# A change to a kernel

A Trainium2 kernel in raw Bass for eight cores. Each change is traced through the code before it is run; then its result is given, and at the end why.

## The inputs

From the reference program:

~~~python
D_MODEL = 2048
BATCH = 1
SEQ = 16384
DEPTH = 1
MIX_WIDTH = D_MODEL
A_HEAD_DIM = 128
A_WIDTH = MIX_WIDTH // 2
A_HEADS = A_WIDTH // A_HEAD_DIM
A_PATTERNS = ((128, 1), (512, 4), (2048, 16))
B_HEAD_DIM = 64
B_WIDTH = MIX_WIDTH - A_WIDTH
B_HEADS = B_WIDTH // B_HEAD_DIM
B_KV_HEADS = 2
B_GROUP = B_HEADS // B_KV_HEADS
B_KV_WIDTH = B_KV_HEADS * B_HEAD_DIM
B_WINDOW = 128
IN_WIDTH = 3 * A_WIDTH + B_WIDTH + 2 * B_KV_WIDTH
FF_MULTIPLE = 256
D_FF = ((8 * D_MODEL + 3 * FF_MULTIPLE - 1) // (3 * FF_MULTIPLE)) * FF_MULTIPLE
BLOCK = 128
ROPE_THETA = 10000.0
ALPHA = (2 * DEPTH) ** 0.25
BETA = (8 * DEPTH) ** -0.25
LN_EPS = 1e-5
RMS_EPS = 1e-6
kernel_name = "hymba_dilated_sinkswa_deepnorm_swiglu"
def setup_inputs(seed: int = 0) -> dict:
    key = jax.random.key(seed)
    ks = jax.random.split(key, 14)
    f32 = jnp.float32
    x = jax.random.normal(ks[0], (BATCH, SEQ, D_MODEL), f32)
    col_scale = jnp.asarray(np.concatenate([
        np.ones(2 * A_WIDTH, np.float32), np.full(A_WIDTH, BETA, np.float32),
        np.ones(B_WIDTH + B_KV_WIDTH, np.float32), np.full(B_KV_WIDTH, BETA, np.float32)]))
    w_in = jax.random.normal(ks[1], (DEPTH, D_MODEL, IN_WIDTH), f32) * (D_MODEL ** -0.5) * col_scale
    b_in = 0.02 * jax.random.normal(ks[2], (DEPTH, IN_WIDTH), f32)
    sinks = 0.5 * jax.random.normal(ks[3], (DEPTH, B_HEADS), f32)
    g_mix_a = 1.0 + 0.02 * jax.random.normal(ks[4], (DEPTH, A_WIDTH), f32)
    g_mix_b = 1.0 + 0.02 * jax.random.normal(ks[5], (DEPTH, B_WIDTH), f32)
    w_out = jax.random.normal(ks[6], (DEPTH, MIX_WIDTH, D_MODEL), f32) * (MIX_WIDTH ** -0.5) * BETA
    ln1_g = 1.0 + 0.02 * jax.random.normal(ks[7], (DEPTH, D_MODEL), f32)
    ln1_b = 0.02 * jax.random.normal(ks[8], (DEPTH, D_MODEL), f32)
    w_up = jax.random.normal(ks[9], (DEPTH, D_MODEL, 2 * D_FF), f32) * (D_MODEL ** -0.5) * BETA
    w_down = jax.random.normal(ks[10], (DEPTH, D_FF, D_MODEL), f32) * (D_FF ** -0.5) * BETA
    ln2_g = 1.0 + 0.02 * jax.random.normal(ks[11], (DEPTH, D_MODEL), f32)
    ln2_b = 0.02 * jax.random.normal(ks[12], (DEPTH, D_MODEL), f32)
    return {"x": x, "w_in": w_in, "b_in": b_in, "sinks": sinks, "g_mix_a": g_mix_a,
            "g_mix_b": g_mix_b, "w_out": w_out, "ln1_g": ln1_g, "ln1_b": ln1_b,
            "w_up": w_up, "w_down": w_down, "ln2_g": ln2_g, "ln2_b": ln2_b}
~~~

## The kernel

This version passes the check below. Parts that the changes do not touch are left out, as marked.

~~~python
import math
from contextlib import ExitStack
import numpy as np
import concourse.bass as bass
import concourse.mybir as mybir
from concourse.bass_utils import run_bass_kernel_spmd
F32 = mybir.dt.float32
BF16 = mybir.dt.bfloat16
AF = mybir.ActivationFunctionType
ALU = mybir.AluOpType
NCORES = 8
S = 16384
# ... lines 13 to 21 left out
TS = 512
NT = TOK // TS
ROW = 1024
HALO = 66
class Prog:
    def __init__(self, eng):
        self.eng = eng
        self.passed = {}
    def wait_ge(self, sem, value):
        if value > self.passed.get(sem, 0):
            self.passed[sem] = value
            self.eng.wait_ge(sem, value)
def projection_tiles():
    out = [("k0", i, tt) for tt in range(4) for i in range(8)]
    out += [("v0", g, m) for g in range(2) for m in range(16)]
    out += [("kh", 0, 0), ("vh", 0, 0)]
    out += [("kb", 0, tt) for tt in range(4)] + [("vb", 0, tt) for tt in range(4)]
    out += [("q", j, tt) for j in range(8) for tt in range(4)]
    out += [("v1", g, m) for g in range(2) for m in range(16)]
    out += [("k1", i, tt) for i in range(8) for tt in range(4)]
    return out
TILES = projection_tiles()
NO = {t: n for n, t in enumerate(TILES)}
TURNED = ("k0", "kh", "kb", "q", "k1")
VALUES = ("v0", "v1")
def running(kinds):
    out, c = [], 0
    for t in TILES:
        c += t[0] in kinds
        out.append(c)
    return out
# ... lines 53 to 58 stand in the diff
    if kind == "k0":
        return a, 1
    if kind in ("kh", "kb"):
        return 3, 2
    if kind in ("vh", "vb"):
        return 4, 2
    if kind == "q":
        return Q_SLOT[a]
    if kind == "k1":
        return K_SLOT[a]
    return (7 + a, 2 - a) if a < 2 else (a % 2, 5 + a // 2)
TOGETHER = (8, 9, 10, 11)
def bank_of(n):
    return 3 + n - 8 if n in TOGETHER else n % 2 if n < 168 else 1 - n % 2
def before_of(n):
    if n in TOGETHER:
        return -1
    return n - 6 if n in (12, 13) else n - 2 if n < 168 else 167
LEAD, STEPS_B = 25, 64
ATT_B = [0] * 104
for si_ in range(STEPS_B):
    ATT_B[LEAD + (si_ + 1) * (95 - LEAD) // STEPS_B - 1] += 1
FIRST_B = [sum(ATT_B[:k]) for k in range(105)]
def step_b(si):
    return si // 32, (si % 32) // 2, si % 2 == 0
SQ_B = [172 + j for j in range(8)]
SQ_A = [180 + j for j in range(8)]
SUM_A = [186 + j // 3 for j in range(8)]
# ... lines 87 to 97 left out
def build(debug=False):
# ... lines 99 to 125 left out
    with stack:
        ARENA_EL = 106400
        arena = stack.enter_context(nc.sbuf_tensor("arena", [128, ARENA_EL], BF16))
        PB = [stack.enter_context(nc.psum_tensor("pb%d" % i, [128, 512], F32)) for i in range(7)]
        PT = stack.enter_context(nc.psum_tensor("pt", [128, 1024], BF16))
        banks = [PB[i][:, :] for i in range(7)] + [PT[:, :].bitcast(F32)]
        def sem(name):
            return stack.enter_context(nc.semaphore(name))
        def sems(name, n):
            return [sem("%s%d" % (name, i)) for i in range(n)]
        def at(o, n, dty):
            nel = n * (2 if dty == F32 else 1)
            assert o + nel <= ARENA_EL, (o, nel)
            v = arena[:, o:o + nel]
            return v.bitcast(F32) if dty == F32 else v
        cur = {"o": 0}
        def take(n, dty):
            ap = at(cur["o"], n, dty)
            cur["o"] = (cur["o"] + n * (2 if dty == F32 else 1) + 15) // 16 * 16
            return ap
        def ring(n, dty, count):
            return [take(n, dty) for i in range(count)]
        cst = take(4 * 128, BF16)
        IDENT, PERMA, PERMB, ONES = (cst[:, i * 128:(i + 1) * 128] for i in range(4))
        binb = take(NCH_IN, F32)
        gmix = take(KC, F32)
        lnp = take(4 * KC, F32).rearrange("p (a b) -> p a b", a=4)
        lnp_flat = lnp.rearrange("p a b -> p (a b)")
        esink = take(8, F32)
        h_base = cur["o"]
        cur["o"] += 2560
# ... lines 157 to 162 stand in the diff
        ropeA = ring(1024, F32, 4)
        o_w = cur["o"]
        wsl = ring(KC * 128, BF16, 5)
        t1 = ring(512, F32, 2)
        t2 = take(512, F32)
        o_bva = cur["o"]
        bva = take(1024, F32)
        kbh = take(128, BF16)
        vbh = take(128, BF16)
        yro = ring(512, BF16, 4)
        o_h = cur["o"]
        xh = [[take(KC * 256, BF16) for i in range(2)] for t_ in range(4)]
        wsl += [at(o_rb + i * 2048, 2048, BF16) for i in range(4)]
        vw_rb = at(o_rb, KC * 512, BF16)
        vw_x3 = at(o_rb + 8192 + 3 * KC * 512, KC * 512, BF16)
        vw_w = at(o_w, KC * 512, BF16)
        spill_k = [at(o_rb + 8192 + 2 * KC * 512 + i * 512, 512, BF16) for i in range(16)]
        spill_v = [at(o_w + i * 512, 512, BF16) for i in range(12)]
        spill_o = [at(o_h + 4096 + i * 512, 512, BF16) for i in range(8)]
        halo_x = at(o_h, 4 * KC * 512, BF16).rearrange("p (t k c) -> p t k c", t=4, k=KC)
        cur["o"] = o_h
        kTB = take(TOK, BF16)
        vTB = take(TOK, BF16)
        cur["o"] += 4096
        q4 = []
        for g in range(2):
            q4.append(take(4 * TOK, BF16))
            cur["o"] += 640 if g == 0 else 0
# ... lines 191 to 201 left out
        k1 = [take(17 * 128, BF16), at(o_bva, 17 * 128, BF16)]
        maskA = at(o_w + 2 * KC * 128, 12 * 512, BF16)
        qa = [at(h_base + i * 512, 512, BF16) for i in range(2)]
        rs_first = [vblk[0][:, i * 1024:(i + 1) * 1024].bitcast(F32) for i in range(2)]
        psum = [[at(h_base + 1024 + (3 * i + j) * 512, 512, BF16) for j in range(3)] for i in range(2)]
        cur["o"] = h_base + FC * ROW
# ... lines 208 to 213 left out
        acc = [[at(o_r8 + (2 * h + i) * ROW, TS, F32) for i in range(2)] for h in range(2)]
# ... lines 215 to 221 left out
        rq = accb + [at(o_ab + 1024 + 10240 + i * TS, TS, BF16) for i in range(2)]
        sq4 = sq + zb
        tmp1 = at(o_ab, TS, F32)
        o_w2 = cur["o"]
        w2 = ring(FC * 128, BF16, 2) + [at(o_wk, FC * 128, BF16)]
        mc = [[at(o_w2 + FC * 128 + (2 * h + i) * ROW, TS, F32) for i in range(2)] for h in range(2)]
        o_x = cur["o"]
        zacc = at(o_x - 3072, TS, F32)
        zcast = [at(o_x - 2048 + i * TS, TS, BF16) for i in range(2)]
        xt = [ring(TS, BF16, KC) for t in range(2)]
        zr = ring(TS, F32, KC)
        zx = [at(o_x + i * ROW, TS, F32) for i in range(KC)]
        sq1 = take(TS, F32)
        za = zr + [at(h_base + i * ROW, TS, F32) for i in range(4)]
        hrow = [at(h_base + (f + 12) % FC * ROW, 2 * TS, BF16) for f in range(FC)]
        yt_o = (h_base + 4 * ROW, o_w2)
        yt = [[at(o + c * TS, TS, BF16) for c in range(KC)] for o in yt_o]
        wo = [at(h_base + (12 + 2 * n) * ROW, KC * 128, BF16) for n in range(KC)]
        wv = [at(h_base + (20 + 4 * i) * ROW, KC * 256, BF16) for i in range(2)]
        o_z = o_x + 2 * KC * TS
        a11, a12, a21, a22 = (at(o_x + i * 4096, 4096, BF16) for i in range(4))
        s1, s2, s5 = (at(o_z + i * ROW, 4096, BF16) for i in (12, 8, 4))
        s6, s7 = a21, a12
        u1, u6 = (at(o_sg + i * ROW, 1024, BF16) for i in range(2))
        u3, u4, u7 = (at(o_xr + i * ROW, 1024, BF16) for i in range(3))
        c22 = [at(o_r8 + i * ROW, TS, F32) for i in range(2)]
        m2s, c11 = (at(o_r8 + i * ROW, TS, F32) for i in (2, 3))
        g21 = xr[3]
        zrow = [at(h_base + i * ROW, TS, F32) for i in range(12)]
        w_in, xh_in, xo_in = sems("w_in", 9), [sems("xh_in%d_" % t, 2) for t in range(4)], sems("xo_in", 4)
        ropeA_in, ropeB_in = sems("ropeA_in", 4), sems("ropeB_in", 4)
        cst_in, binb_in, bva_in, small_in = sem("cst_in"), sem("binb_in"), sem("bva_in"), sem("small_in")
        vx3_in, vrb_in, vww_in = sem("vx3_in"), sem("vrb_in"), sem("vww_in")
        maskA_in, maskB_in = sem("maskA_in"), sem("maskB_in")
        k0_out, v0_out, o_out = sems("k0_out", 4), sems("v0_out", 3), sems("o_out", 2)
        ysB_out, yro_out = sems("ysB_out", 2), sems("yro_out", 4)
        kT_in, v_in = sems("kT_in", 2), sems("v_in", 2)
        y_in, wo_in, xr_in = sems("y_in", 4), sems("wo_in", 4), sems("xr_in", 4)
# ... lines 260 to 266 stand in the diff
        q_full, q_dve, k1_set = sem("q_full"), sem("q_dve"), sem("k1_set")
        sa_full, sa_exp, sa_mask, pv_full = sem("sa_full"), sem("sa_exp"), sem("sa_mask"), sem("pv_full")
        la_inv, ya_set = sem("la_inv"), sem("ya_set")
        qa_set, ps_set, l_full = sem("qa_set"), sem("ps_set"), sem("l_full")
        sqa_set, ss_full, rt_set, sc_set = (sem(n) for n in ("sqa_set", "ss_full", "rt_set", "sc_set"))
        o_full, z_set, st_set, st_full = (sem(n) for n in ("o_full", "z_set", "st_set", "st_full"))
        zs_set, zs_full = sem("zs_set"), sem("zs_full")
        fin_dve, fin_act, ln1_dve, x_set = (sem(n) for n in ("fin_dve", "fin_act", "ln1_dve", "x_set"))
        m_full, copy_set, comb_set, us_set = (sem(n) for n in ("m_full", "copy_set", "comb_set", "us_set"))
        xs_dve, xs_pool, gate_set, h_set = (sem(n) for n in ("xs_dve", "xs_pool", "gate_set", "h_set"))
        dn_full, r_set, zz_set, zsq_set, acc_set = (sem(n) for n in ("dn_full", "r_set", "zz_set", "zsq_set", "acc_set"))
        cast_set, tot_full, ln2_dve, ln2_act, ln2_pool, mc_set = (
            sem(n) for n in ("cast_set", "tot_full", "ln2_dve", "ln2_act", "ln2_pool", "mc_set"))
        pe, act, dve, pool, sp = Prog(nc.tensor), Prog(nc.scalar), Prog(nc.vector), Prog(nc.gpsimd), Prog(nc.sync)
        scale_a, scale_b = 1.0 / math.sqrt(128.0), 1.0 / math.sqrt(64.0)
        def x_cols(half, tt, kc, lo, hi):
            if half == 0:
                return xh[tt][kc // 8][:, (kc % 8) * 512 + lo:(kc % 8) * 512 + hi]
            return xo[tt][:, kc * 512 + lo:kc * 512 + hi]
        def by_block(t, tt):
            return t.rearrange("p (b c i) -> p c b i", b=16, c=4)[:, tt, :, :]
        def by4(t):
            return t.rearrange("p (m a) -> p a m", a=4)
        def like(ap, dst):
            return ap if len(dst.shape) == 2 else ap.rearrange("p (a b) -> p a b", a=dst.shape[1])
        def turned_to(n):
            kind, a, b = TILES[n]
            if kind == "k0":
                return spill_k[(8 * b + a) % 16]
            if kind == "k1":
                return spill_o[(4 * a + b) % 8]
            if kind == "kh":
                return kbh
            if kind == "kb":
# ... lines 301 to 303 left out
        sB = [banks[3], banks[4], banks[7]]
        sA, QA = [banks[3], banks[4], banks[7]], [banks[0], banks[2]]
        OA, LA = [banks[5], banks[1]], banks[6]
        def turn_bank(n):
            return banks[2] if n < 168 else banks[6]
        def segments(u):
            r, i = u // 6, u % 6
            h, k = r // 4, r % 4
            kt = kT[h % 2]
            own, halo, blk = kt[:, TOK:2 * TOK], kt[:, 0:TOK], k1[h % 2]
            p2 = lambda j: own[:, 512 * k + 128 * j:512 * k + 128 * j + 128] if j >= 0 else halo[:, 512 * k + 384:512 * k + 512]
            p3 = lambda t, a: by4(t[:, 512 * k:512 * k + 512])[:, a, :]
            p1 = lambda b: blk[:, 128 * (b + 1):128 * (b + 2)]
            if i == 0:
                return [(p2(-1), 33 + k, 0, 128, ("c", 0)), (p2(0), 17 + 4 * k, 128, 256, ("c", 0)),
                        (p2(1), 17 + 4 * k + 1, 384, 128, ("c", 128))]
            if i == 1:
                return [(p2(1), 17 + 4 * k + 1, 0, 128, ("c", 256)), (p2(2), 17 + 4 * k + 2, 128, 256, ("c", 256)),
                        (p2(3), 17 + 4 * k + 3, 384, 128, ("c", 384))]
            if i in (2, 3):
                v0 = (37 if i == 2 else 53) + 4 * k
                return [(p3(halo if i == 2 else own, a), v0 + a, 128 * a, 128, ("a", a)) for a in range(4)]
            b0 = 0 if i == 4 else 8
            segs = [(p1(b0 - 1), b0, 0, 32, ("c", 32 * b0))]
            segs += [(p1(b), b + 1, 32 + 64 * (b - b0), 64, ("c", 32 * b)) for b in range(b0, b0 + 7)]
            return segs + [(p1(b0 + 7), b0 + 8, 480, 32, ("c", 32 * (b0 + 7)))]
        def query_view(t, where, n):
            return by4(t)[:, where[1], :] if where[0] == "a" else t[:, where[1]:where[1] + n]
# ... lines 332 to 347 stand in the diff
            before = before_of(n)
            if n == 169:
                pe.wait_ge(q_dve, 3)
            elif before >= 0 and TILES[before][0] in VALUES:
# ... lines 352 to 358 stand in the diff
                    pe.wait_ge(vrb_in if a else vx3_in, 16)
                    w = vw_rb if a else vw_x3
                else:
                    pe.wait_ge(vrb_in if a else vww_in, 32 if a else 16)
                    pe.wait_ge(xo_in[tt], 16)
                    w = vw_rb if a else vw_w
                for kc in range(KC):
                    ins = nc.tensor.matmul(pb, x_cols(half, tt, kc, s0, s0 + 128), w[:, kc * 512:(kc + 1) * 512],
                                           start=(kc == 0), stop=(kc == KC - 1))
                ins.then_inc(acc_full, 1)
            else:
                s, load = slot_of(kind, a)
                w = wsl[s]
                pe.wait_ge(w_in[s], 16 * load)
                for kc in range(KC):
                    if kind in ("kh", "vh"):
                        o, x = pb[:, 0:128].rearrange("p (a b) -> p a b", a=4), halo_x[:, :, kc, 480:512]
# ... lines 376 to 384 stand in the diff
                        o, x = pb, x_cols(1, b, kc, 0, 512)
                    ins = nc.tensor.matmul(o, w[:, kc * 128:(kc + 1) * 128], x, start=(kc == 0), stop=(kc == KC - 1))
                ins.then_inc(acc_full, 1)
            if after_turn:
                pe_turn(n - 1)
        def pe_tiles_together():
            for half in range(2):
                pe.wait_ge(xh_in[1][half], 16)
                for n in TOGETHER:
                    kind, a, b = TILES[n]
                    s, load = slot_of(kind, a)
                    if half == 0:
                        pe.wait_ge(w_in[s], 16 * load)
                    for kc in range(8 * half, 8 * half + 8):
                        ins = nc.tensor.matmul(banks[bank_of(n)], wsl[s][:, kc * 128:(kc + 1) * 128],
# ... lines 400 to 409 stand in the diff
                if i:
                    pe.wait_ge(vt_copied, i)
                for j in range(min(8, 17 - 8 * i)):
                    b = 8 * i + j - 1
                    src = vbh if b < 0 else vTB[:, 128 * b:128 * b + 128]
                    ins = nc.tensor.transpose(PT[:, j * 128:(j + 1) * 128], src, IDENT)
                ins.then_inc(vt_full, 1)
        def pe_score_b(si):
            g, qb, prev = step_b(si)
            kb = qb - 1 if prev else qb
            qv = q4[g].rearrange("p (a w) -> p a w", w=512)
            pe.wait_ge(rope_dve, 3 * TURN_NO[NO["q", 4 * g + 3, 3]])
            pe.wait_ge(vt_copied, 3)
            for e in range(2):
                s = 2 * si + e
                lo, hi = 64 * e, 64 * e + 64
                kk = kbh[lo:hi, :] if kb < 0 else kTB[lo:hi, 128 * kb:128 * kb + 128]
                if s >= 3:
                    pe.wait_ge(sb_exp, s - 2)
                nc.tensor.matmul(sB[s % 3].rearrange("p (a w) -> p a w", w=32), kk, qv[lo:hi, :, 32 * qb:32 * qb + 32],
                                 start=True, stop=True).then_inc(sb_full, 1)
        def pe_value_b(si):
            g, qb, prev = step_b(si)
            kb = qb - 1 if prev else qb
            pe.wait_ge(sb_mask, 2 * si + 2)
            if prev and si >= 2:
                pe.wait_ge(lb_sum, si // 2)
                pe.wait_ge(yb_set, si // 2)
            for e in range(2):
                v0 = (kb + 1) * 128 + 64 * e
# ... lines 440 to 445 left out
        def pe_query(r, lo, hi):
            h, k = r // 4, r % 4
            s, load = slot_of("qa", h)
            if lo == 0:
                pe.wait_ge(w_in[s], 16 * load)
                if r == 0:
                    pe.wait_ge(acc_act, ACT_NO[166])
                elif r == 1:
                    pe.wait_ge(rope_dve, 3 * TURN_NO[167] - 1)
                else:
                    pe.wait_ge(q_dve, 4 * (r - 2) + 3)
                    if r == 2:
                        pe.wait_ge(acc_act, ACT_NO[169])
            for kc in range(lo, hi):
                ins = nc.tensor.matmul(QA[r % 2], wsl[s][:, kc * 128:(kc + 1) * 128], x_cols(1, k, kc, 0, 512),
                                       start=(kc == 0), stop=(kc == KC - 1))
# ... lines 462 to 482 left out
        def pe_value_a(u):
            r, i = u // 6, u % 6
            h = r // 4
            ob, p_ = OA[r % 2], pba[i]
# ... lines 487 to 490 left out
            elif i == 0 and r == 1:
                pe.wait_ge(acc_act, ACT_NO[169])
# ... lines 493 to 496 left out
            for j, (keys, vi, o, n, where) in enumerate(segs):
                ins = nc.tensor.matmul(query_view(ob, where, n), v_[:, vi * 128:(vi + 1) * 128], p_[:, o:o + n],
                                       start=(i == 0 and j == 0), stop=(i == 5 and j == len(segs) - 1), skip_group_check=True)
            ins.then_inc(pv_full, 1)
        def pe_sums_a(r):
# ... lines 502 to 504 left out
            else:
                pe.wait_ge(rope_dve, 3 * TURN_NO[169])
# ... lines 507 to 560 left out
        def pe_out_part(t, n, lo, hi, begins, ends):
# ... lines 562 to 572 left out
            for kc in range(lo, hi):
                ins = nc.tensor.matmul(out_bank(k), wo[n][:, kc * 128:(kc + 1) * 128], yt[t % 2][kc],
                                       start=(begins and kc == lo), stop=(ends and kc == hi - 1))
            if ends:
                ins.then_inc(o_full, 1)
        def pe_up(g, j):
# ... lines 579 to 616 left out
            for kc in range(8):
                ins = nc.tensor.matmul(pb, w[:, kc * 128:(kc + 1) * 128], x[:, kc * TS:(kc + 1) * TS],
                                       start=(j < 4 and kc == 0), stop=(j > 2 and kc == 7), skip_group_check=True)
# ... lines 620 to 645 left out
        def pe_program():
            for n in range(HALO):
                if n == TOGETHER[0]:
                    pe_tiles_together()
                elif n not in TOGETHER:
# ... lines 651 to 662 left out
            pe_turn(167)
            pe_tile(168)
            pe_tile(169)
            pe_turn(169)
# ... lines 667 to 706 left out
                            if t + 1 < NT and SQ_STEP[g][j] == n - 1:
                                pe_square_sum(t + 1, 8 * (1 - g) + j)
            for f in range(FC):
                for j in range(7):
                    pe_up(f, j)
                    if f == 0 and j == 0:
                        pe_stats(62)
                        pe_stats(63)
            for i in range(32):
                pe_down(0, i, i // 2, i % 2, 0, FC)
            for f in range(FC):
                for j in range(7):
                    pe_up(FC + f, j)
                    if f < 2 and j == 0:
                        pe_totals(f)
            for i, (n, h) in enumerate(TAIL):
                if i == 29:
                    pe_down(1, i, n, h, 0, 24)
                    pe_totals(2)
                    pe_down(1, i, n, h, 24, FC)
                else:
                    pe_down(1, i, n, h, 0, FC)
            pe_totals(3)
        def act_evict(n):
            kind, a, b = TILES[n]
            ch = {"k0": 8 + a, "k1": 8 + a, "q": 16 + a, "kh": 24, "kb": 24, "vh": 25, "vb": 25}[kind]
            w = 128 if kind in ("kh", "vh") else 512
            src = banks[bank_of(n)][:, 0:w]
# ... lines 735 to 749 stand in the diff
                act.wait_ge(sb_full, s + 1)
                if si >= 2:
                    act.wait_ge(ob_full, si - 1)
                nc.scalar.activation(out=pb4[s % 4], in_=sB[s % 3], func=AF.Exp, scale=scale_b).then_inc(sb_exp, 1)
        def act_inverse_b(b):
            l_ = lsb4[b % 2]
            act.wait_ge(lb_sum, b + 1)
            nc.scalar.activation(out=l_, in_=l_, func=AF.Ln).then_inc(lb_inv, 1)
            act.wait_ge(lb_inv, 2 * b + 1)
            nc.scalar.activation(out=l_, in_=l_, func=AF.Exp, scale=-1.0).then_inc(lb_inv, 1)
        def act_exp_a(u):
            r, i = u // 6, u % 6
            act.wait_ge(sa_full, u + 1)
            if u < 6:
                act.wait_ge(ob_full, 64)
                act.wait_ge(yb_set, 32)
            else:
                act.wait_ge(pv_full, u - 5)
                act.wait_ge(ps_set, 3 * (r - 1) + i // 2 + 1)
            nc.scalar.activation(out=pba[i], in_=sA[u % 3], func=AF.Exp, scale=scale_a).then_inc(sa_exp, 1)
        def act_query_a(r):
            act.wait_ge(q_dve, 4 * r + 4)
            if r >= 2:
                act.wait_ge(sa_full, 6 * (r - 2) + 4)
            nc.scalar.copy(out=qa[r % 2].rearrange("p (a m) -> p a m", a=4), in_=by4(qr[r % 3])).then_inc(qa_set, 1)
        def act_inverse_a(r):
            l_ = lsb[r % 2]
            act.wait_ge(l_full, r + 1)
# ... lines 778 to 782 left out
        def act_square(t, j):
            c = CH_ORDER[j]
            if t == 0:
                dst = kT[0][:, 512 * (j % 8):512 * (j % 8) + 512]
# ... lines 787 to 793 left out
            else:
                dst = rq[j % 4]
# ... lines 796 to 800 left out
            nc.scalar.activation(out=dst, in_=yt[t % 2][c], func=AF.Square).then_inc(sqa_set, 1)
# ... lines 802 to 844 left out
        def act_up_copy(g, i):
            src, dst = ((banks[0], c22[g % 2]), (banks[1], m2s), (banks[2], c11))[i]
# ... lines 847 to 858 left out
            nc.scalar.copy(out=dst, in_=src).then_inc(copy_set, 1)
# ... lines 860 to 932 left out
        def act_program():
# ... lines 934 to 937 left out
            act_evict(NO["kh", 0, 0])
            act_evict(NO["vh", 0, 0])
            for k in range(104):
                if TILES[HALO + k][0] not in VALUES:
# ... lines 942 to 1004 left out
                    act_finish(4 + f, sq1)
                act_up_copy(FC + f, 1)
                act_up_copy(FC + f, 2)
                act_silu(FC + f, 0)
                act_silu(FC + f, 1)
                if 1 <= f <= 32:
                    act_ln2(f - 1)
            for i, (n, h) in enumerate(TAIL):
                if i < 29:
                    act_residual(32 + i)
                if i == 29:
                    for j in range(29, 32):
                        act_residual(32 + j)
                    act_finish(6, tmp1)
                act_sum_squares(1, 32 + i, n, h)
                if i == 29:
                    act_tail_copies(0)
                    for m in range(6):
                        act_tail(0, m)
                if i == 30:
                    for m in range(6, 13):
                        act_tail(0, m)
            for m in range(13, 16):
                act_tail(0, m)
            act_finish(7, tmp1)
            act_tail_copies(1)
            for m in range(16):
                act_tail(1, m)
        def dve_turn(n):
# ... lines 1034 to 1040 stand in the diff
            elif kind in ("kb", "q"):
                tab = ropeB[b]
                dve.wait_ge(ropeB_in[b], 16)
            else:
                tab = ropeA[b]
                dve.wait_ge(ropeA_in[b], 16 if kind == "k0" else 32)
            if n >= 168:
# ... lines 1048 to 1054 stand in the diff
                c = 8 * b + a
                dve.wait_ge(k0_out[c // 4 % 4], 64 * (c // 16))
            elif kind == "k1":
                c = 32 + 4 * a + b
                dve.wait_ge(o_out[c // 4 % 2], 64 * (c // 8))
            dst = turned_to(n)
            dve.wait_ge(rope_dve, 3 * r + 2)
            nc.vector.tensor_tensor(out=dst, in0=like(a_, dst), in1=like(b_, dst), op=ALU.add).then_inc(rope_dve, 1)
        def dve_value(n):
            kind, g, m = TILES[n]
            c = 16 * g + m
            if kind == "v0":
                dst = spill_v[c % 12]
                dve.wait_ge(v0_out[c // 4 % 3], 64 * (c // 12))
            else:
                dst = spill_o[c % 8]
                dve.wait_ge(o_out[c // 4 % 2], 64 * (c // 8))
            dve.wait_ge(bva_in, 16)
            dve.wait_ge(acc_full, n + 1)
            nc.vector.tensor_tensor(out=dst, in0=banks[bank_of(n)], in1=bva[:, g * 512:(g + 1) * 512],
                                    op=ALU.add).then_inc(acc_val, 1)
        def dve_mask_b(si):
            g, qb, prev = step_b(si)
            mi = (2 if qb == 0 else 1) if prev else 0
            dve.wait_ge(maskB_in, 16)
            for e in range(2):
                s = 2 * si + e
                dve.wait_ge(sb_exp, s + 1)
# ... lines 1083 to 1097 left out
        def dve_query(r, part):
            h, k = r // 4, r % 4
            cs, sn = ropeA[k][:, 0:512], ropeA[k][:, 512:1024]
            a_, b_, qb_ = t1[r % 2], t2, QA[r % 2]
            bias = binb[:, h:h + 1]
            if part == 0:
# ... lines 1104 to 1107 left out
                dve.wait_ge(rope_dve, 3 * TURN_NO[169 if r else 167])
                nc.vector.scalar_tensor_tensor(out=a_, in0=qb_, scalar=bias, in1=cs, op0=ALU.add,
                                               op1=ALU.mult).then_inc(q_dve, 1)
                nc.vector.scalar_tensor_tensor(out=b_[0:64, :], in0=qb_[64:128, :], scalar=bias[64:128], in1=sn[64:128, :],
                                               op0=ALU.add, op1=ALU.mult).then_inc(q_dve, 1)
            elif part == 1:
                nc.vector.scalar_tensor_tensor(out=b_[64:128, :], in0=qb_[0:64, :], scalar=bias[0:64], in1=sn[0:64, :],
                                               op0=ALU.add, op1=ALU.mult).then_inc(q_dve, 1)
            else:
# ... lines 1117 to 1121 left out
                nc.vector.tensor_tensor(out=qr[r % 3], in0=a_, in1=b_, op=ALU.subtract).then_inc(q_dve, 1)
        def dve_turn_k(h, c):
# ... lines 1124 to 1129 left out
            if c == 0:
                nc.vector.tensor_copy(out=k1[h % 2][:, 0:128].rearrange("p (c i) -> p c i", c=4),
                                      in_=src[:, 0:TOK].rearrange("p (c w) -> p c w", c=4)[:, :, 480:512]).then_inc(k1_set, 1)
            nc.vector.tensor_copy(out=k1[h % 2][:, 128:].rearrange("p (b c i) -> p c b i", b=16, c=4)[:, c, :, :],
# ... lines 1134 to 1220 left out
        def dve_weights(g, i):
            b11, b12, b21, b22 = (up_block(g, b) for b in range(4))
            dst, x, y, op, product = ((u1, b11, b22, ALU.add, 1), (u6, b11, b12, ALU.add, 4), (u7, b21, b22, ALU.add, 5),
# ... lines 1224 to 1240 left out
            nc.vector.tensor_tensor(out=dst, in0=x, in1=y, op=op).then_inc(us_set, 1)
# ... lines 1242 to 1244 left out
        def dve_x_sum(p, i, q):
            dst, x, y, op = (v if e == 3 else v[:, q * 1024:(q + 1) * 1024] for e, v in enumerate(x_sum(i)))
# ... lines 1247 to 1254 left out
            nc.vector.tensor_tensor(out=dst, in0=x, in1=y, op=op).then_inc(xs_dve, 1)
# ... lines 1256 to 1277 left out
            p, h = c // 2, c % 2
            i = [30, 31, 28, 31][c]
            dve.wait_ge(acc_set, acc_no(32 * p + i))
            if c:
                dve.wait_ge(tot_full, c)
            else:
                dve.wait_ge(ss_full, 64)
            if c == 3:
                dve.wait_ge(fin_dve, 14)
            for j in range(2):
                nc.vector.tensor_copy(out=accb[j], in_=acc[h][j]).then_inc(cast_set, 1)
        def dve_ln2(m):
            h, n = m // 16, m % 16
            mu, vr = stat_banks(h)
            z = wk[m % 4]
            dve.wait_ge(fin_act, 3 * (4 + h) + 3)
            dve.wait_ge(wk_in[m % 4], 16 * (8 + m // 4 + 1))
            nc.vector.tensor_tensor(out=z, in0=z, in1=mu, op=ALU.subtract).then_inc(ln2_dve, 1)
            dve.wait_ge(ln2_dve, 2 * m + 1)
            nc.vector.tensor_tensor(out=z, in0=z, in1=vr, op=ALU.mult).then_inc(ln2_dve, 1)
        def dve_tail(h, n):
            if n % 3 == 2:
                return
            mu, vr = stat_banks(h)
            z, k = zz_of(1, n, h), 64 + 2 * (11 * h + n - n // 3)
            dve.wait_ge(mc_set, 2 * h + 2)
            nc.vector.tensor_tensor(out=z, in0=z, in1=mu, op=ALU.subtract).then_inc(ln2_dve, 1)
            dve.wait_ge(ln2_dve, k + 1)
# ... lines 1306 to 1313 stand in the diff
                if TILES[n][0] in VALUES:
# ... lines 1315 to 1321 stand in the diff
                if k == 11:
                    for i in range(3):
                        w = min(8, 17 - 8 * i) * 128
                        dve.wait_ge(vt_full, i + 1)
                        nc.vector.tensor_copy(out=vnat[:, i * 1024:i * 1024 + w], in_=PT[:, 0:w]).then_inc(vt_copied, 1)
                for si in range(FIRST_B[k], FIRST_B[k + 1]):
                    if si and si % 2 == 0:
                        dve_sums_b(si // 2 - 1)
                    dve_mask_b(si)
                    if si and si % 2 == 0:
                        dve_finish_b(si // 2 - 1)
                if FIRST_B[k + 1] == STEPS_B and ATT_B[k]:
                    dve_sums_b(31)
                    dve_finish_b(31)
            dve_turn(167)
            for part in range(3):
                dve_query(0, part)
            for c in range(4):
                dve_turn_k(0, c)
            dve_turn(168)
            dve_turn(169)
            for u in range(200):
                r, i = u // 6, u % 6
                h, k = r // 4, r % 4
                if u < 192:
                    dve_mask_a(u)
                    if k >= 2 and i in (0, 2) and h + 1 < 8:
                        dve_turn_k(h + 1, 2 * (k - 2) + i // 2)
# ... lines 1350 to 1424 left out
                    dve_finish(6, tmp1)
                dve_down(32 + i, i, n, h)
                if i == 28:
                    dve_cast(2)
                if i == 29:
                    for m in range(6):
                        dve_tail(0, m)
                if i == 30:
                    for m in range(6, 13):
                        dve_tail(0, m)
            dve_cast(3)
            for m in range(13, 16):
                dve_tail(0, m)
            dve_finish(7, tmp1)
            for m in range(16):
                dve_tail(1, m)
        def pool_w(ch, s):
            nc.gpsimd.dma_start(out=wsl[s], in_=win_d[ch]).then_inc(w_in[s], 16)
        def pool_y(t, lo, hi):
            dst = at(yt_o[t % 2] + lo * TS, (hi - lo) * TS, BF16).rearrange("p (c w) -> p c w", w=TS)
            nc.gpsimd.dma_start(out=dst, in_=ys_d[lo:hi, :, t * TS:(t + 1) * TS].rearrange("c p w -> p c w")).then_inc(y_in[2 * (t % 2) + (lo == 0)], 16)
        def pool_xh(tt, i):
            nc.gpsimd.dma_start(out=xh[tt][i], in_=xT_d[0, tt, :, i * KC * 256:(i + 1) * KC * 256]).then_inc(xh_in[tt][i], 16)
        def pool_rope_a(half, tt):
            nc.gpsimd.dma_start(out=ropeA[tt], in_=ropeA_d[half, tt]).then_inc(ropeA_in[tt], 16)
        def pool_xo(tt):
            nc.gpsimd.dma_start(out=xo[tt], in_=xT_d[1, tt]).then_inc(xo_in[tt], 16)
        def pool_sums_a(r, j):
# ... lines 1453 to 1459 stand in the diff
            if j == 1:
                pair, dst = two.rearrange("p (t a m) -> p t a m", t=2, a=4), by4(dst)
            else:
                w = 128 if j == 0 else 32
                pair, dst = two.rearrange("p (n t w) -> p t n w", t=2, w=w), dst.rearrange("p (n w) -> p n w", w=w)
            nc.gpsimd.tensor_tensor(out=dst, in0=pair[:, 0, :, :], in1=pair[:, 1, :, :], op=ALU.add).then_inc(ps_set, 1)
        WK_ALL = [16 * c for c in (22, 22, 21, 21)]
        def pool_x_sum(i, q):
            dst, x, y, op = x_sum(i)
            v = slice(q * 1024, (q + 1) * 1024)
            pool.wait_ge(x_set, 32)
            pool.wait_ge(ln1_dve, 64 if i == 0 else 72)
            if i == 2:
                pool.wait_ge(xs_pool, 4)
            nc.gpsimd.tensor_tensor(out=dst[:, v], in0=x[:, v], in1=y[:, v], op=op).then_inc(xs_pool, 1)
        def pool_z_sum(t, n):
            k = 16 * t + n
            pool.wait_ge(z_set, k + 1)
            if n == 1:
                pool.wait_ge(zs_set, 16 * t)
            else:
                pool.wait_ge(zs_set, k - 1)
            if n == 15 and t >= 2:
                pool.wait_ge(zs_full, t - 1)
            first = z_of(t, 0) if n == 1 else zacc
            nc.gpsimd.tensor_tensor(out=zcast[t % 2] if n == 15 else zacc, in0=first, in1=z_of(t, n),
                                    op=ALU.add).then_inc(zs_set, 2 if n == 15 else 1)
        def pool_program():
# ... lines 1488 to 1503 left out
            pool.wait_ge(acc_full, NO["k0", 7, 3] + 1)
# ... lines 1505 to 1510 left out
            for tt in range(4):
                pool.wait_ge(rope_dve, 3 * TURN_NO[NO["k0", 7, tt]])
# ... lines 1513 to 1524 left out
            pool.wait_ge(acc_full, NO["kb", 0, 3] + 1)
# ... lines 1526 to 1536 left out
            pool.wait_ge(rope_dve, 3 * TURN_NO[NO["q", 7, 3]])
# ... lines 1538 to 1542 left out
            pool.wait_ge(acc_full, NO["k1", 0, 3] + 1)
            pool_w(13, 4)
            pool.wait_ge(acc_full, NO["k1", 1, 3] + 1)
# ... lines 1546 to 1548 left out
            pool.wait_ge(acc_full, NO["k1", 2, 3] + 1)
            pool_w(15, 1)
            pool.wait_ge(acc_full, NO["k1", 5, 3] + 1)
# ... lines 1552 to 1554 left out
            for r in range(32):
                pool_sums_a(r, 0)
                pool_sums_a(r, 1)
                if r == 0:
                    for h in (2, 3):
                        pool.wait_ge(acc_full, NO["k1", h + 4, 3] + 1)
# ... lines 1561 to 1683 left out
        def sp_store_keys(n):
            kind, i, tt = TILES[n]
            half = int(kind == "k1")
            c = 32 + 4 * i + tt if half else 8 * tt + i
            c0 = half * TOK + tt * 512
            sp.wait_ge(rope_dve, 3 * TURN_NO[n])
            nc.sync.dma_start(out=kvs_d[i, :, c0:c0 + 512],
                              in_=turned_to(n)).then_inc(o_out[c // 4 % 2] if half else k0_out[c // 4 % 4], 16)
        def sp_store_values(n):
            kind, g, m = TILES[n]
# ... lines 1694 to 1699 left out
        def sp_program():
# ... lines 1701 to 1711 left out
            for k in range(102):
# ... lines 1713 to 1720 left out
                if TILES[n - 1][0] == "k1":
                    sp_store_keys(n - 1)
                if TILES[n][0] == "v1":
# ... lines 1724 to 1806 left out
def _masks(core):
# ... lines 1808 to 1818 left out
    for k in range(4):
        qn = 4 * np.arange(32)[None, :] + k
        c1, p1 = z(kn <= qn), z(kn >= qn)
        first.append(cat(off(p1), c1, *([p1, c1] * 7)))
        second.append(cat(*([p1, c1] * 8)))
# ... lines 1824 to 1835 left out
def prepare_inputs(x, w_in, b_in, sinks, g_mix_a, g_mix_b, w_out, ln1_g, ln1_b, w_up, w_down, ln2_g, ln2_b):
# ... lines 1837 to 1871 left out
    for c in range(NCORES):
# ... lines 1873 to 1885 left out
        in_maps.append(m)
    return in_maps
_NC_CACHE = {}
def kernel(**inputs):
# ... lines 1890 to 1895 left out
    for c in range(NCORES):
# ... lines 1897 to 1899 left out
        outs.append(o)
    out = np.concatenate(outs, 0)[None].astype(np.float32)
    return np.ascontiguousarray(out)
~~~

## The check

Each version is built for the chip and then run in the instruction-level simulator with its race detector on. The run must end, and the outputs must be finite and agree with the reference within bounds. A version can fail by a data race, a semaphore race, a deadlock, NaN or inf, wrong values, a read of memory that it has not written, or a refusal by the build. The simulator fills memory that was never written with NaN and refuses most reads of bytes that still belong to an earlier tile.

## Change 1, to the kernel above

~~~diff
--- before.py
+++ after.py
@@ -53,6 +53,28 @@
 TURN_NO = running(TURNED)
 ACT_NO = running(TURNED + ("vh", "vb"))
 VAL_NO = running(VALUES)
+def by_matrix(n):
+    kind = TILES[n][0]
+    return kind in ("kh", "kb", "q") or kind == "k1" and n >= 166
+def by_dma(n):
+    return TILES[n][0] in ("k0", "k1") and n < 166
+MATRIX_NO, SWAP_NO, MATRIX_BEFORE, PRE_OF, PRE_BEFORE = [], [], [], [], []
+last_matrix_, users_, swaps_, matrices_ = -1, {}, 0, 0
+for n_ in range(len(TILES)):
+    MATRIX_BEFORE.append(last_matrix_)
+    buf_ = -1
+    if by_dma(n_):
+        buf_ = swaps_ % 3
+        swaps_ += 1
+    elif by_matrix(n_):
+        buf_ = matrices_ % 2
+        matrices_ += 1
+        last_matrix_ = n_
+    SWAP_NO.append(swaps_)
+    MATRIX_NO.append(matrices_)
+    PRE_OF.append(buf_)
+    PRE_BEFORE.append(users_.get(buf_, -1))
+    users_[buf_] = n_
 Q_SLOT = [(0, 2), (1, 2), (2, 2), (3, 3), (4, 3), (0, 3), (1, 3), (4, 4)]
 K_SLOT = [(4, 5), (0, 4), (1, 4), (2, 3), (3, 4), (4, 6), (0, 5), (1, 5)]
 def slot_of(kind, a):
@@ -157,6 +179,8 @@
         pre = ring(512, BF16, 2)
         ropeBh = take(256, F32)
         assert cur["o"] == h_base + 4096
+        pre.append(at(h_base, 512, BF16))
+        swapped = [at(h_base + 512 + i * 512, 512, BF16) for i in range(3)]
         o_rb = cur["o"]
         ropeB = ring(1024, F32, 4)
         xo = ring(KC * 512, BF16, 4)
@@ -260,7 +284,7 @@
         wk_out, wk_in, zd_out = sems("wk_out", 6), sems("wk_in", 4), sems("zd_out", 4)
         w2_in, wv_in, out_out = sems("w2_in", 3), sems("wv_in", 2), sem("out_out")
         acc_full, acc_act, acc_val = sem("acc_full"), sem("acc_act"), sem("acc_val")
-        rot_full, rope_dve = sem("rot_full"), sem("rope_dve")
+        rot_full, rope_dve, swap_in = sem("rot_full"), sem("rope_dve"), sems("swap_in", 3)
         vt_full, vt_copied, gmix_set, esink_set = sem("vt_full"), sem("vt_copied"), sem("gmix_set"), sem("esink_set")
         sb_full, sb_exp, sb_mask = sem("sb_full"), sem("sb_exp"), sem("sb_mask")
         ob_full, lb_sum, lb_inv, yb_set = sem("ob_full"), sem("lb_sum"), sem("lb_inv"), sem("yb_set")
@@ -332,16 +356,15 @@
         def y0_of(r):
             return yt[0][r // 4] if r % 4 == 0 else yro[(r - r // 4 - 1) % 4]
         def pe_turn(n):
-            r = TURN_NO[n] - 1
             w = 128 if TILES[n][0] == "kh" else 512
             perm = PERMA if TILES[n][0] in ("k0", "k1") else PERMB
             pe.wait_ge(cst_in, 16)
             pe.wait_ge(acc_act, ACT_NO[n])
-            if r >= 1:
-                pe.wait_ge(rope_dve, 3 * r - 1)
+            if MATRIX_BEFORE[n] >= 0:
+                pe.wait_ge(rope_dve, 3 * TURN_NO[MATRIX_BEFORE[n]] - 1)
             if n == 168:
                 pe.wait_ge(lb_sum, 32)
-            nc.tensor.matmul(turn_bank(n)[:, 0:w], perm, pre[r % 2][:, 0:w], start=True, stop=True).then_inc(rot_full, 1)
+            nc.tensor.matmul(turn_bank(n)[:, 0:w], perm, pre[PRE_OF[n]][:, 0:w], start=True, stop=True).then_inc(rot_full, 1)
         def pe_tile(n):
             kind, a, b = TILES[n]
             pb = banks[bank_of(n)]
@@ -352,7 +375,7 @@
                 pe.wait_ge(acc_val, VAL_NO[before])
             elif before >= 0:
                 pe.wait_ge(acc_act, ACT_NO[before])
-            after_turn = n > 0 and n != 168 and TILES[n - 1][0] in TURNED
+            after_turn = n > 0 and n != 168 and by_matrix(n - 1)
             if kind in VALUES:
                 half, tt, s0 = int(kind == "v1"), b // 4, (b % 4) * 128
                 if kind == "v0":
@@ -376,9 +399,6 @@
                     elif kind == "k0":
                         if kc % 8 == 0:
                             pe.wait_ge(xh_in[b][kc // 8], 16)
-                        if kc == 8 and a == 0 and after_turn:
-                            pe_turn(n - 1)
-                            after_turn = False
                         o, x = pb, x_cols(0, b, kc, 0, 512)
                     else:
                         pe.wait_ge(xo_in[b], 16)
@@ -400,10 +420,6 @@
                                                x_cols(0, b, kc, 0, 512), start=(kc == 0), stop=(kc == KC - 1))
                     if half == 1:
                         ins.then_inc(acc_full, 1)
-                        if n > TOGETHER[0]:
-                            pe_turn(n - 1)
-                    elif n == TOGETHER[0]:
-                        pe_turn(n - 1)
         def pe_turn_v():
             pe.wait_ge(acc_act, ACT_NO[NO["vb", 0, 3]])
             for i in range(3):
@@ -735,15 +751,20 @@
             act.wait_ge(binb_in, 16)
             act.wait_ge(acc_full, n + 1)
             if kind in TURNED:
-                r = TURN_NO[n] - 1
-                dst = pre[r % 2][:, 0:w]
-                if r >= 2:
-                    act.wait_ge(rot_full, r - 1)
-                    act.wait_ge(rope_dve, 3 * (r - 2) + 1)
+                dst = pre[PRE_OF[n]][:, 0:w]
+                if PRE_BEFORE[n] >= 0:
+                    act.wait_ge(rope_dve, 3 * TURN_NO[PRE_BEFORE[n]] - 1)
             else:
                 dst = vbh if kind == "vh" else by_block(vTB, b)
             nc.scalar.activation(out=dst, in_=like(src, dst), func=AF.Identity, bias=binb[:, ch:ch + 1],
                                  scale=1.0).then_inc(acc_act, 1)
+            if by_dma(n):
+                d = SWAP_NO[n] - 1
+                act.wait_ge(acc_act, ACT_NO[n])
+                if d >= 3:
+                    act.wait_ge(swap_in[d % 3], 32 * (d // 3))
+                nc.scalar.dma_start(out=swapped[d % 3][0:64, :], in_=dst[64:128, :]).then_inc(swap_in[d % 3], 16)
+                nc.scalar.dma_start(out=swapped[d % 3][64:128, :], in_=dst[0:64, :]).then_inc(swap_in[d % 3], 16)
         def act_exp_b(si):
             for e in range(2):
                 s = 2 * si + e
@@ -1034,7 +1055,8 @@
             kind, a, b = TILES[n]
             r = TURN_NO[n] - 1
             w = 128 if kind == "kh" else 512
-            a_, b_, p_, q_ = t1[r % 2][:, 0:w], t2[:, 0:w], pre[r % 2][:, 0:w], turn_bank(n)[:, 0:w]
+            a_, b_, p_ = t1[r % 2][:, 0:w], t2[:, 0:w], pre[PRE_OF[n]][:, 0:w]
+            q_ = swapped[PRE_OF[n]] if by_dma(n) else turn_bank(n)[:, 0:w]
             if kind == "kh":
                 tab = ropeBh
                 dve.wait_ge(small_in, 64)
@@ -1048,7 +1070,10 @@
                 dve.wait_ge(q_dve, 4)
             dve.wait_ge(acc_act, ACT_NO[n])
             nc.vector.tensor_tensor(out=a_, in0=p_, in1=tab[:, 0:w], op=ALU.mult).then_inc(rope_dve, 1)
-            dve.wait_ge(rot_full, r + 1)
+            if by_dma(n):
+                dve.wait_ge(swap_in[PRE_OF[n]], 32 * ((SWAP_NO[n] - 1) // 3 + 1))
+            else:
+                dve.wait_ge(rot_full, MATRIX_NO[n])
             dve.wait_ge(rope_dve, 3 * r)
             nc.vector.tensor_tensor(out=b_, in0=q_, in1=tab[:, w:2 * w], op=ALU.mult).then_inc(rope_dve, 1)
             if kind == "k0":
@@ -1306,8 +1331,8 @@
             nc.vector.tensor_tensor(out=z, in0=z, in1=vr, op=ALU.mult).then_inc(ln2_dve, 1)
         def dve_program():
             for n in range(HALO):
-                if n and TILES[n - 1][0] in TURNED:
-                    dve_turn(n - 1)
+                if n >= 2 and by_dma(n - 2):
+                    dve_turn(n - 2)
                 if n == 48:
                     dve.wait_ge(small_in, 64)
                     nc.vector.tensor_scalar(out=gmix, in0=gmix, scalar1=32.0, scalar2=None, op0=ALU.mult).then_inc(gmix_set, 1)
@@ -1315,7 +1340,9 @@
                     dve_value(n)
             for k in range(102):
                 n = HALO + k
-                if TILES[n - 1][0] in TURNED:
+                if by_dma(n - 2):
+                    dve_turn(n - 2)
+                if by_matrix(n - 1):
                     dve_turn(n - 1)
                 if TILES[n][0] in VALUES:
                     dve_value(n)
@@ -1453,7 +1480,7 @@
             pool.wait_ge(sa_mask, 6 * r + 2 * j + 2)
             if r == 1 and j == 0:
                 pool.wait_ge(rope_dve, 3 * TURN_NO[169])
-                pool.wait_ge(rot_full, TURN_NO[169])
+                pool.wait_ge(rot_full, MATRIX_NO[169])
             elif r >= 2:
                 pool.wait_ge(l_full, r - 1)
             dst, two = psum[r % 2][(0, 2, 1)[j]], p6[:, 1024 * j:1024 * j + 1024]
~~~

### Trace

1. Hunks in order.
- Tables: `by_matrix`, `by_dma`, `MATRIX_NO`, `SWAP_NO`, `MATRIX_BEFORE`, `PRE_OF`, `PRE_BEFORE`.
- Memory: a third `pre` at `h_base`, three `swapped` buffers at `h_base + 512 + i * 512`.
- Semaphores: `swap_in`, three of them.
- `pe_turn`: wait on the previous matrix turn only; `pre[PRE_OF[n]]`.
- `pe_tile`: `after_turn` uses `by_matrix(n - 1)`; the early turn in the k0 branch is removed.
- `pe_tiles_together`: its turns are removed.
- `act_evict`: destination and waits by `PRE_OF`/`PRE_BEFORE`; two DMAs on the ACT queue swap the partition halves.
- `dve_turn`: second operand from `swapped` or the turn bank; new wait.
- `dve_program`: the halo loop chooses turns by `by_dma(n - 2)`, the 102-trip loop by `by_dma(n - 2)` and `by_matrix(n - 1)`.
- `pool_sums_a`: waits `MATRIX_NO[169]`.

2. Tile numbers. From `projection_tiles()`: k0 is 0..31, v0 32..63, kh 64, vh 65, kb 66..69, vb 70..73, q 74..105, v1 106..137, k1 138..169. `HALO = 66`, so kh and vh are the last two halo tiles. `by_dma` holds for 0..31 and 138..165. `by_matrix` holds for 64, 66..69, 74..105 and 166..169. Together they cover `TURNED` exactly, with no overlap. `TURN_NO[31] = 32`, `TURN_NO[64] = 33`, `TURN_NO[66] = 34`. `MATRIX_NO[64] = 1`, `MATRIX_NO[66] = 2`.

3. Space. `h_base` reserves 2560 elements. Two `pre` of 512 and `ropeBh` of 512 bring it to 4096, which matches the assert. The new views occupy `h_base`..`h_base + 2048`, inside the reserve, so nothing grows. `qa` and `psum` also live from `h_base` on, in the attention of the first kind, after the turns. Whether another early buffer sits there depends on lines 191 to 201, which are left out.

4. First k0 trips. Tile 0: `PRE_OF` 0, `PRE_BEFORE` -1. ACT writes `pre[0]`, then waits `acc_act` at `ACT_NO[0] = 1`, its own completion, before issuing two DMAs that read it. Each adds 16 to `swap_in[0]`. DVE waits `32 * ((1 - 1) // 3 + 1) = 32`, which is both DMAs in full. The Trainium skill's DMA page says that only the full count means the data has landed, so a shared semaphore waited at the full sum of 32 is sound.

5. Reuse. Does tile 3 overwrite `pre[0]` or `swapped[0]` while still in use? `PRE_BEFORE[3] = 0`, and ACT waits `rope_dve` at `3 * 1 - 1 = 2`, the second multiply of turn 0. That multiply read `swapped[0]`, having waited for both DMAs, and the first multiply read `pre[0]`. ACT also waits `swap_in[0]` at 32 before new increments. The last k0 tile, n = 31, has d = 31, buffer 1, previous user 28, and waits 86, the second multiply of turn 28. Closed for k0.

6. Does the swap compute what `PERMA` did? `dve_query` multiplies rows 64..127 by `sn[64:128]` into rows 0..63 and subtracts; the opposite half is done alike. Both halves subtract, so the signs sit in `sn`, and the permutation must be an unsigned half swap for the add in `dve_turn` to agree. The two DMAs perform that swap. Both are plain 64-partition copies from ACT's queue with equal dtypes, which is a legal HWDGE form. `q_` in bf16 from SBUF with an fp32 table is an ordinary VectorE operand pair starting at partition 0.

7. k0 progress. PE tile n waits for eviction n - 2, or the `before_of` variant around `TOGETHER`. ACT eviction n waits for turn n - 3. DVE runs turn n - 2 at loop trip n and none waits on a later one. Tiles 8..11 no longer need `pe_turn`, since all are `by_dma`. In trips 2..33 DVE issues turns 0..31; `dve_value(32)` falls between turns 30 and 31 and waits only for its own tile and bias. The k0 turns leave `rope_dve` at 96.

8. The kh turn, n = 64. PE: `pe_tile(65)` has `by_matrix(64)` true, so it calls `pe_turn(64)`; `MATRIX_BEFORE[64] = -1`, so there is no `rope_dve` wait, and `rot_full` becomes 1. Which DVE trip issues `dve_turn(64)`? The removed line did it at halo trip 65, through `TILES[n - 1][0] in TURNED`. The new halo loop has only `if n >= 2 and by_dma(n - 2)`, whose last trips test `by_dma(62)` and `by_dma(63)`, both values tiles.

9. The second loop starts at n = 66. It tests `by_dma(64)`, false because kind "kh" is not in `("k0", "k1")`, and `by_matrix(65)`, false because "vh" is not a matrix kind. At n = 67 it tests `by_dma(65)` and `by_matrix(66)`. So no trip reaches 64. Both loop heads are fully printed: the hunks cover old lines 1306 to 1313 and 1315 to 1321, line 1314 is the `VALUES` test, and the rest of the body prints no other turn. The kh turn is dropped on DVE.

10. Consequence at the next matrix turn, n = 66. PE in `pe_tile(67)` calls `pe_turn(66)`, which waits `rope_dve` at `3 * TURN_NO[64] - 1 = 98`. DVE at n = 67 calls `dve_turn(66)` with r = 33: its first multiply raises `rope_dve` from 96 to 97, then it waits `rot_full` at `MATRIX_NO[66] = 2`. `rot_full` is 1 and only the waiting `pe_turn(66)` can raise it. Even past that, DVE waits `rope_dve` at 99.

11. Could another engine raise `rope_dve`? Every printed increment of it is in `dve_turn`, three per call, which is what all the `3 * TURN_NO` waits count. ACT also stops: eviction 67 uses buffer 0 with `PRE_BEFORE[67] = 64`, so it waits 98. PE, ACT and DVE are then all blocked, with `rope_dve` at 97 and no producer left.

12. Remaining places. The k1 DMA tiles 138..165 have d = 32..59; turn 165 and then turn 166 run at n = 167, and 167..169 are called explicitly, so order by `TURN_NO` would hold. `MATRIX_NO[169]` is 41, the number of matrix turns, which suits the pool wait. `kbh` would also stay unwritten without turn 64, but its first read comes in the window attention, whose score waits on q turns that never occur.

13. Weighing. A stop at tile 66 is certain on every schedule: PE needs 98 from DVE, while DVE needs the second `rot_full` from PE, because turn 64 is skipped. The halo phase before it orders its new buffers by the printed waits; only unseen users of the `h_base` reserve could give an earlier race. The missing kh data would be a later symptom that is never reached. The forecast is a deadlock.

Verdict before the run: it deadlocks (chance of passing: 2 in 100).

### Result

The version deadlocked.

~~~text
DeadlockException: Deadlock detected!
simulate(): machine quiescent with 5 timeline(s) still parked — deadlock:
  Core 0: DVE waits for PE, PE waits for DVE.
  Core 0: DVE is stuck at I-21626 (EventSemaphore, just before kernel.py:1078): rot_full (Sem192) is 1 and must be >= 2. PE I-1219 (Matmult, kernel.py:367) would add 1, but comes 1 instruction after I-1218, where PE is stuck; 39 more instructions would add to it.
  Core 0: PE is stuck at I-1218 (EventSemaphore, just before kernel.py:367): rope_dve (Sem193) is 97 and must be >= 98. DVE I-21628 (TensorTensor, kernel.py:1078) would add 1, but comes 2 instructions after I-21626, where DVE is stuck; 202 more instructions would add to it.
  Core 0: SP is stuck at I-27805 (EventSemaphore, just before kernel.py:1725): acc_val (Sem191) is 32 and must be >= 33. DVE I-21968 (TensorTensor, kernel.py:1099) would add 1, but comes 342 instructions after I-21626, where DVE is stuck; 31 more instructions would add to it.
  Core 0: ACT is stuck at I-17543 (EventSemaphore, just before kernel.py:759): rope_dve (Sem193) is 97 and must be >= 98. DVE I-21628 (TensorTensor, kernel.py:1078) would add 1, but comes 2 instructions after I-21626, where DVE is stuck; 202 more instructions would add to it.
  Core 0: PL is stuck at I-26842 (EventSemaphore, just before kernel.py:1469): acc_full (Sem189) is 68 and must be >= 70. PE I-1236 (Matmult, kernel.py:406) would add 1, but comes 18 instructions after I-1218, where PE is stuck; 101 more instructions would add to it.
~~~

## Trying a fix

Steps 8 to 11 found it: no DVE trip issues `dve_turn(64)`, so `rope_dve` stays at 97 below 98 for PE and ACT, and `rot_full` at 1 below 2 for DVE. The halo loop must issue matrix turns again, at trip 65, keeping `TURN_NO` order.

~~~diff
--- before.py
+++ after.py
@@ -1334,4 +1334,6 @@
                 if n >= 2 and by_dma(n - 2):
                     dve_turn(n - 2)
+                if n and by_matrix(n - 1):
+                    dve_turn(n - 1)
                 if n == 48:
                     dve.wait_ge(small_in, 64)
~~~

At halo trip 65 turn 64 needs `rot_full` 1, which `pe_turn(64)` supplies after `pe_tile(65)` without waiting on DVE. It raises `rope_dve` from 96 to 99, so the waits at 98 and 99 clear, and `kbh` is written. Later turns keep `TURN_NO` order, up to 41 matrix turns. No buffer or semaphore is added. The remaining risk is an unseen user of `h_base`, or a left-out wait that relied on the old turn timing; neither looks likely. Chance of passing: 87 in 100.

The patched version passed the check.

The run confirms that the patched version ends with correct values in the simulator; it was not run on a chip. The patch cures the fault with no order beyond the missing turn's and gives up nothing of the change. The cause says "The halo loop must issue matrix turns again", but by the printed waits a `dve_turn(64)` between the two loops would serve too. The words "without waiting on DVE" hold only for the direct waits of `pe_turn(64)`. Before it, `pe_tile(65)` waits for `acc_val` at `VAL_NO[63]` = 32, and the eviction of tile 64, which the turn reads, waits for `rope_dve` at 3 * 31 - 1 = 92. DVE issues both of these before `dve_turn(64)`, so they close no cycle. The run also clears the forecast's open risks at `h_base` and in the left-out waits, as far as the simulator checks them.

## Why change 1 failed

The deciding rule is the code's own count: every wait written as `3 * TURN_NO` presumes that each turn up to that tile has run, so one dropped turn leaves the count short. Before the change `TILES[n - 1][0] in TURNED` caught the last halo turn, tile 64, at n = 65. A chip would hang as well: the Trainium skill's debugging page lists unsatisfiable semaphore waits as a cause of hangs.

The trace in hindsight. The forecast was right. Step 9 decided it, showing that no loop trip reaches turn 64; steps 10 and 11 gave the counts at which PE, ACT and DVE stop. These hold when recounted, as do `MATRIX_NO[169]` = 1 + 4 + 32 + 4 = 41 and the wait for tile 31, 3 * 29 - 1 = 86.

Step 3 left unseen users of the `h_base` reserve open, and step 6 inferred the unsigned swap from `dve_query`. The patched version keeps both and passes, which settles them for the simulator. The unwritten `kbh` of step 12 is cured by the same call, since turn 64 writes it.

To carry over. When one loop condition over tile kinds is split into several, list every tile index at the loop boundaries and check that each old call is still issued once, above all where waits count those calls cumulatively.
